# A change to a kernel

A Trainium2 kernel in Tile. Each change is traced through the code before it is run; then its result is given, and at the end why.

## The inputs

From the reference program:

~~~python
D_MODEL = 1024
BATCH = 1
SEQ = 512
DEPTH = 1
CHUNK = 64
Q_BLOCK = 128
HEAD_DIM = 64
H_DIFF = 4
H_FOX = 6
H_CHUNK = 6
N_PREV_CHUNKS = 8
REL_CLIP = 128
D_FF = 2816
CONV_WIDTH = 3
PLE_DIM = 256
EPS = 1e-6
NEG_INF = -1e30
W_DIFF = H_DIFF * HEAD_DIM
W_FOX = H_FOX * HEAD_DIM
W_CHUNK = H_CHUNK * HEAD_DIM
MIX_WIDTH = W_DIFF + W_FOX + W_CHUNK
IN_SIZES = (W_DIFF,) * 5 + (W_FOX,) * 3 + (H_FOX,) + (W_CHUNK,) * 3
IN_COLS = sum(IN_SIZES)
IN_SPLITS = tuple(int(c) for c in np.cumsum(IN_SIZES)[:-1])
ALIBI_SLOPES = tuple(2.0 ** (-8.0 * (h + 1) / H_DIFF) for h in range(H_DIFF))
kernel_name = "hymba_style_chunk_causal_hybrid_block"
_drawn_inputs = setup_inputs
def setup_inputs(seed: int = 0) -> dict:
    key = jax.random.key(seed)
    ks = jax.random.split(key, 20)
    f32 = jnp.float32
    nrm = lambda k, shape, s: jax.random.normal(k, shape, f32) * s
    gain = lambda k, shape: 1.0 + 0.05 * jax.random.normal(k, shape, f32)
    return {
        "x": jax.random.normal(ks[0], (BATCH, SEQ, D_MODEL), f32),
        "p": jax.random.normal(ks[1], (DEPTH, BATCH, SEQ, PLE_DIM), f32),
        "ln_mix": gain(ks[2], (DEPTH, D_MODEL)),
        "w_in": nrm(ks[3], (DEPTH, D_MODEL, IN_COLS), D_MODEL ** -0.5),
        "qk_gain": gain(ks[4], (DEPTH, 6, HEAD_DIM)),
        "lam_params": nrm(ks[5], (DEPTH, 4, HEAD_DIM), 0.1),
        "subln_gain": gain(ks[6], (DEPTH, HEAD_DIM)),
        "fgate_bias": jax.random.uniform(ks[7], (DEPTH, H_FOX), f32, 1.0, 4.0),
        "rel_bias": nrm(ks[8], (DEPTH, H_CHUNK, 2 * REL_CLIP + 1), 0.1),
        "w_out": nrm(ks[9], (DEPTH, MIX_WIDTH, D_MODEL), MIX_WIDTH ** -0.5),
        "ln_ffn": gain(ks[10], (DEPTH, D_MODEL)),
        "w_up": nrm(ks[11], (DEPTH, D_MODEL, 2 * D_FF), D_MODEL ** -0.5),
        "conv_w": nrm(ks[12], (DEPTH, CONV_WIDTH, 2 * D_FF), CONV_WIDTH ** -0.5),
        "conv_b": nrm(ks[13], (DEPTH, 2 * D_FF), 0.02),
        "w_down": nrm(ks[14], (DEPTH, D_FF, D_MODEL), D_FF ** -0.5),
        "ln_ple": gain(ks[15], (DEPTH, D_MODEL)),
        "w_ple_gate": nrm(ks[16], (DEPTH, D_MODEL, D_MODEL), D_MODEL ** -0.5),
        "w_ple_proj": nrm(ks[17], (DEPTH, PLE_DIM, D_MODEL), PLE_DIM ** -0.5),
    }
def setup_inputs(seed=0):
    import zlib
    import numpy as np
    out = dict(_drawn_inputs(seed))
    spreads = {}
    factors = {'subln_gain': 2.674, 'rel_bias': 8.0, 'conv_b': 4.475, 'ln_ple': 21.549}
    for name, (base, spread) in spreads.items():
        noise = np.random.default_rng([zlib.crc32(name.encode()), seed]).standard_normal(out[name].shape)
        drawn = base * np.exp(spread * noise) if base else spread * noise
        out[name] = __import__('jax').numpy.asarray(drawn.astype(out[name].dtype))
    for name, factor in factors.items():
        out[name] = (out[name] * factor).astype(out[name].dtype)
    return out
~~~

## The kernel

This version passes the check below.

~~~python
from contextlib import ExitStack
import concourse.bass as bass
import concourse.tile as tile
from concourse import mybir
from concourse.masks import make_identity
from concourse._compat import with_exitstack
F32 = mybir.dt.float32
F32R = mybir.dt.float32r
BF16 = mybir.dt.bfloat16
AF = mybir.ActivationFunctionType
ALU = mybir.AluOpType
AX = mybir.AxisListType
P = 128
D = 1024
S = 512
NT = S // P
KD = D // P
HD = 64
FF = 2816
NF = FF // P
PLE = 256
EPS = 1e-6
NEG = -1e30
CLIP = 128
NREL = 2 * CLIP + 1
LAM0 = 0.2
SLOPES = [2.0 ** (-8.0 * (h + 1) / 4) for h in range(4)]
IN_COLS = 3590
@with_exitstack
def kernel_body(ctx: ExitStack, tc: tile.TileContext, x, p, ln_mix, w_in, qk_gain,
                             lam_params, subln_gain, fgate_bias, rel_bias, w_out, ln_ffn, w_up,
                             conv_w, conv_b, w_down, ln_ple, w_ple_gate, w_ple_proj, out):
    nc = tc.nc
    x = x[0]
    p = p[0, 0]
    out = out[0]
    w_in, w_out, w_up, w_down = w_in[0], w_out[0], w_up[0], w_down[0]
    w_ple_gate, w_ple_proj = w_ple_gate[0], w_ple_proj[0]
    def f32(ap):
        return ap.bitcast(F32)
    cp = ctx.enter_context(tc.tile_pool(name="cp", bufs=1))
    dp = ctx.enter_context(tc.tile_pool(name="dp", bufs=1, space=bass.MemoryType.DRAM))
    ps = ctx.enter_context(tc.tile_pool(name="ps", bufs=1, space=bass.MemoryType.PSUM))
    def bank(tag, name):
        return ps.tile([P, 512], F32, tag=tag, bufs={"z": 2, "s": 2, "t": 3, "o": 1}[tag], name=name)
    Th = [cp.tile([P, 4, S], F32R, tag=f"Th{g}", name=f"Th{g}") for g in range(2)]
    Tl = [cp.tile([P, 4, S], F32R, tag=f"Tl{g}", name=f"Tl{g}") for g in range(2)]
    ident = cp.tile([P, P], F32, tag="ident", name="ident")
    make_identity(nc, ident)
    nhalf = cp.tile([P, 8], F32, tag="nhalf", name="nhalf")
    nc.vector.memset(nhalf, -0.5)
    onec = cp.tile([P, 1], F32, tag="onec", name="onec")
    nc.vector.memset(onec, 1.0)
    rstd = cp.tile([P, NT, 4], F32, tag="rstd", name="rstd")
    nc.scalar.preload_act_table_set("natural_log_exp_and_others")
    cols0 = cp.tile([P, 96], F32, tag="cols0", name="cols0")
    cols1 = cp.tile([P, 96], F32, tag="cols1", name="cols1")
    def load_gain(pool, tag, bufs, vec, name):
        g = pool.tile([P, D], F32, tag=tag, bufs=bufs, name=name)
        nc.sync.dma_start(out=g, in_=bass.AP(vec.tensor, vec.offset, [[0, P], [1, D]]))
        return g
    pi_cm = tc.tile_pool(name="pi", bufs=1)
    pi = pi_cm.__enter__()
    W = {"pool": pi, "n": 768, "raw": 3, "hi": 7, "lo": 7}
    def load_w(src_fn, n, name):
        wp, we = W["pool"], W["n"]
        raw = wp.tile([P, we], F32, tag="wraw", bufs=W["raw"], name=f"{name}_r")
        for dst, src in src_fn(raw):
            nc.sync.dma_start(out=dst, in_=src)
        hi = wp.tile([P, we], F32R, tag="whi", bufs=W["hi"], name=f"{name}_h")
        lo = wp.tile([P, we], F32R, tag="wlo", bufs=W["lo"], name=f"{name}_l")
        nc.scalar.copy(hi[:, :n], raw[:, :n])
        nc.vector.tensor_tensor(out=lo[:, :n], in0=raw[:, :n], in1=f32(hi[:, :n]), op=ALU.subtract)
        return hi, lo
    def load_rect(w, k0, nk, c0, ncol, name):
        rows = w[k0 * P : (k0 + nk) * P, c0 : c0 + ncol].rearrange("(k p) c -> p k c", p=P)
        def fn(raw):
            return [(raw[:, : nk * ncol].rearrange("p (k c) -> p k c", k=nk), rows)]
        hi, lo = load_w(fn, nk * ncol, name)
        v = lambda t: t[:, : nk * ncol].rearrange("p (k c) -> p k c", k=nk)
        return v(hi), v(lo)
    def mm3(acc, ah, al, bh, bl, first, last):
        nc.tensor.matmul(acc, ah, bh, start=first, stop=False)
        nc.tensor.matmul(acc, ah, bl, start=False, stop=False)
        nc.tensor.matmul(acc, al, bh, start=False, stop=last)
    def token_stats(t, src, junk):
        r = rstd[:, t, :]
        nc.scalar.activation(junk, src, AF.Square, accum_out=r[:, 0:1])
        nc.gpsimd.tensor_scalar(r[:, 1:2], r[:, 0:1], 1.0 / D, EPS, ALU.mult, ALU.add)
        nc.gpsimd.tensor_tensor(out=r[:, 2:3], in0=r[:, 1:2], in1=nhalf[:, 0:1], op=ALU.pow)
        nc.gpsimd.tensor_scalar(r[:, 3:4], r[:, 2:3], r[:, 2:3], 1.0 / HD, ALU.mult, ALU.mult)
    def norm_tile(t, src, gain, name, scaled, tmp):
        if scaled:
            token_stats(t, src, tmp(BF16, 2, f"{name}_sq{t}"))
        for g in range(2):
            hn = tmp(F32, 1, f"{name}_hn{t}_{g}")
            c = slice(g * S, (g + 1) * S)
            if scaled:
                nc.vector.scalar_tensor_tensor(hn, src[:, c], rstd[:, t, 2:3], gain[:, c], ALU.mult, ALU.mult)
            else:
                nc.vector.tensor_tensor(out=hn, in0=src[:, c], in1=gain[:, c], op=ALU.mult)
            pt = bank("t", f"{name}_t{t}_{g}")
            for k in range(4):
                nc.tensor.transpose(pt[:, k * P : (k + 1) * P], hn[:, k * P : (k + 1) * P], ident)
            v = pt.rearrange("p (k c) -> p k c", k=4)
            dh = Th[g][:, :, t * P : (t + 1) * P]
            dl = Tl[g][:, :, t * P : (t + 1) * P]
            nc.scalar.copy(dh, v)
            nc.vector.tensor_tensor(out=dl, in0=v, in1=f32(dh), op=ALU.subtract)
        if not scaled:
            token_stats(t, src, tmp(BF16, 2, f"{name}_sq{t}"))
    def tcol(T, k, t):
        return T[k // 4][:, k % 4, t * P : (t + 1) * P]
    p1 = tc.tile_pool(name="p1", bufs=1, side="right")
    ap = p1.__enter__()
    def in_w(c0, stride, ngrp, extra, name):
        n = ngrp * P + extra
        res = []
        for kk in range(KD // 2):
            def fn(raw):
                v = raw[:, : 2 * n].rearrange("p (k c) -> p k c", k=2)
                o = []
                for k in range(2):
                    src = bass.AP(w_in.tensor, w_in.offset + (2 * kk + k) * P * IN_COLS + c0,
                                  [[IN_COLS, P], [stride, ngrp], [1, P]])
                    o.append((v[:, k, 0 : ngrp * P].rearrange("p (g c) -> p g c", g=ngrp), src))
                if extra:
                    src = bass.AP(w_in.tensor, w_in.offset + 2 * kk * P * IN_COLS + 2432,
                                  [[IN_COLS, P], [P * IN_COLS, 2], [1, 6]])
                    o.append((v[:, :, ngrp * P : n], src))
                return o
            hi, lo = load_w(fn, 2 * n, f"{name}_{kk}")
            v = lambda t: t[:, : 2 * n].rearrange("p (k c) -> p k c", k=2)
            res.append((v(hi), v(lo)))
        return res, n
    def load_x(t):
        xt = ap.tile([P, D], F32, tag="o", bufs=4, name=f"x{t}")
        nc.sync.dma_start(out=xt, in_=x[t * P : (t + 1) * P, :])
        return xt
    xs = [load_x(0)]
    g_mix = load_gain(ap, "zn", 2, ln_mix[0], "g_mix")
    first_w = in_w(0, 512, 3, 0, "A0")
    for t in range(1, NT):
        xs.append(load_x(t))
    for t in range(NT):
        norm_tile(t, xs[t], g_mix, "n1", False,
                  lambda dt, m, n: ap.tile([P, S * m], dt, tag="opair", bufs=5, name=n))
    rows0 = ap.tile([P, P], F32, tag="e0", bufs=2, name="rows0")
    rows1 = ap.tile([P, P], F32, tag="e0", bufs=2, name="rows1")
    nc.gpsimd.memset(rows0, 0.0)
    nc.gpsimd.memset(rows1, 0.0)
    for j in range(2):
        nc.sync.dma_start(out=rows0[0:6, j * HD : (j + 1) * HD], in_=qk_gain[0])
        nc.sync.dma_start(out=rows0[6:7, j * HD : (j + 1) * HD], in_=subln_gain)
    nc.sync.dma_start(out=rows0[8:52, :], in_=conv_w[0, 0].rearrange("(f p) -> f p", p=P))
    nc.sync.dma_start(out=rows0[52:96, :], in_=conv_w[0, 1].rearrange("(f p) -> f p", p=P))
    nc.sync.dma_start(out=rows1[8:52, :], in_=conv_w[0, 2].rearrange("(f p) -> f p", p=P))
    nc.sync.dma_start(out=rows1[52:96, :], in_=conv_b[0].rearrange("(f p) -> f p", p=P))
    fgb = ap.tile([P, 6], F32, tag="fgb", name="fgb")
    nc.sync.dma_start(out=fgb, in_=bass.AP(fgate_bias.tensor, fgate_bias.offset, [[0, P], [1, 6]]))
    lam_t = ap.tile([P, 4, HD], F32, tag="e1", bufs=2, name="lam_t")
    nc.sync.dma_start(out=lam_t, in_=bass.AP(lam_params.tensor, lam_params.offset, [[0, P], [HD, 4], [1, HD]]))
    relt = ap.tile([6, NREL], F32, tag="e1", bufs=2, name="relt")
    nc.sync.dma_start(out=relt, in_=rel_bias[0])
    pc = bank("t", "pc")
    nc.tensor.transpose(pc[:, 0:P], rows0, ident)
    nc.tensor.transpose(pc[:, P : 2 * P], rows1, ident)
    nc.vector.tensor_copy(cols0, pc[:, 0:96])
    nc.vector.tensor_copy(cols1, pc[:, P : P + 96])
    gq = cp.tile([P, 8], F32, tag="gq", name="gq")
    nc.gpsimd.tensor_scalar(gq[:, 0:6], cols0[:, 0:6], HD ** -0.5, 1.0, ALU.mult, ALU.mult)
    nc.gpsimd.tensor_scalar(gq[:, 6:7], cols0[:, 6:7], 1.0 - LAM0, 1.0, ALU.mult, ALU.mult)
    lam_p = ap.tile([P, 2, HD], F32, tag="e0", bufs=2, name="lam_p")
    nc.vector.tensor_tensor(out=lam_p[:, 0, :], in0=lam_t[:, 0, :], in1=lam_t[:, 1, :], op=ALU.mult)
    nc.vector.tensor_tensor(out=lam_p[:, 1, :], in0=lam_t[:, 2, :], in1=lam_t[:, 3, :], op=ALU.mult)
    lam_s = ap.tile([P, 4], F32, tag="lams", name="lam_s")
    nc.vector.tensor_reduce(out=lam_s[:, 0:2], in_=lam_p, axis=AX.X, op=ALU.add)
    nc.scalar.activation(lam_s[:, 2:4], lam_s[:, 0:2], AF.Exp)
    nlam = ap.tile([P, 1], F32, tag="nlam", name="nlam")
    nc.vector.tensor_tensor(out=nlam, in0=lam_s[:, 3:4], in1=lam_s[:, 2:3], op=ALU.subtract)
    nc.gpsimd.tensor_scalar(nlam, nlam, -LAM0, 1.0, ALU.add, ALU.mult)
    EU = 640
    ec = ap.tile([6, EU - NREL], F32, tag="e2", bufs=2, name="ec")
    nc.vector.memset(ec, 0.0)
    nc.vector.tensor_scalar(ec, ec, relt[:, NREL - 1 : NREL], 1.0, ALU.add, ALU.mult)
    er = ap.tile([6, NREL], F32, tag="e2", bufs=2, name="er")
    rev = bass.AP(relt.tensor, relt.offset + NREL - 1, [relt.ap[0], [-1, NREL]])
    nc.vector.tensor_copy(er, rev)
    rel_d = dp.tile([6, EU], F32, tag="rel_d", name="rel_d")
    nc.sync.dma_start(out=rel_d[:, : EU - NREL], in_=ec)
    nc.sync.dma_start(out=rel_d[:, EU - NREL :], in_=er)
    rel_x = dp.tile([6, P, EU], F32, tag="rel_x", name="rel_x")
    nc.sync.dma_start(out=rel_x, in_=bass.AP(rel_d.tensor, rel_d.offset, [[EU, 6], [0, P], [1, EU]]))
    dist = ap.tile([P, S], F32, tag="fbias", bufs=3, name="dist")
    nc.gpsimd.iota(dist, [[-1, S]], base=384, channel_multiplier=1, allow_small_or_imprecise_dtypes=True)
    nc.vector.scalar_tensor_tensor(dist, dist, -1.0, dist, ALU.mult, ALU.max)
    bones = ap.tile([P, P], F32, tag="bones", name="bones")
    nc.gpsimd.memset(bones, 0.0)
    nc.gpsimd.memset(bones[0:HD, 0:HD], 1.0)
    nc.gpsimd.memset(bones[HD:P, HD:P], 1.0)
    fg = ap.tile([P, NT, P], F32, tag="fbias", bufs=3, name="fg")
    nc.vector.memset(fg, 0.0)
    def qk_zn(z, zn, t, name):
        sq = ap.tile([P, 2 * P], F32, tag="sq", bufs=1, name=f"{name}_sq{t}")
        nc.scalar.activation(sq, z[:, 0 : 2 * P], AF.Square)
        rs = ap.tile([P, 8], F32, tag="rs", bufs=3, name=f"{name}_rs{t}")
        nc.vector.tensor_reduce(out=rs[:, 0:4], in_=sq.rearrange("p (g c) -> p g c", c=HD), axis=AX.X, op=ALU.add)
        nc.gpsimd.tensor_scalar(rs[:, 0:4], rs[:, 0:4], rstd[:, t, 3:4], EPS, ALU.mult, ALU.add)
        nc.gpsimd.tensor_tensor(out=rs[:, 4:8], in0=rs[:, 0:4], in1=nhalf[:, 0:4], op=ALU.pow)
        nc.gpsimd.tensor_scalar(rs[:, 4:8], rs[:, 4:8], rstd[:, t, 2:3], 1.0, ALU.mult, ALU.mult)
        nc.vector.tensor_tensor(out=zn[:, t, :].rearrange("p (g c) -> p g c", c=HD),
                                in0=z[:, 0 : 2 * P].rearrange("p (g c) -> p g c", c=HD),
                                in1=rs[:, 4:8].unsqueeze(2).broadcast_to([P, 4, HD]), op=ALU.mult)
    def split_cols(zn, j, g, name):
        pt = bank("t", f"{name}_p")
        for t in range(NT):
            nc.tensor.transpose(pt[:, t * P : (t + 1) * P], zn[:, t, j * P : (j + 1) * P], ident)
        th = ap.tile([P, S], F32R, tag="qkh", bufs=6, name=f"{name}_h")
        tl = ap.tile([P, S], F32R, tag="qkl", bufs=6, name=f"{name}_l")
        nc.scalar.activation(th, pt, AF.Identity, scale=g)
        nc.vector.scalar_tensor_tensor(tl, pt, g, f32(th), ALU.mult, ALU.subtract)
        return th, tl
    def project(ws, n, t, acc):
        for k in range(KD):
            wh, wl = ws[k // 2]
            mm3(acc[:, :n], tcol(Th, k, t), tcol(Tl, k, t), wh[:, k % 2, :], wl[:, k % 2, :], k == 0, k == KD - 1)
    def in_pair(kind, i):
        name = f"{kind}{i}"
        if kind == "A":
            ws, n = first_w if i == 0 else in_w(i * P, 512, 3, 0, name)
        elif kind == "B":
            ws, n = in_w(1280 + i * P, 384, 3, 0, name)
        else:
            ws, n = in_w(2438 + i * P, 384, 3, 0, name)
        gi = {"A": 0, "B": 2, "C": 4}[kind]
        V = ap.tile([P, NT, 2 * P], F32R, tag="V", bufs=3, name=f"{name}_V")
        zn = ap.tile([P, NT, 2 * P], F32, tag="zn", bufs=2, name=f"{name}_zn")
        for t in range(NT):
            z = bank("z", f"{name}_z{t}")
            project(ws, n, t, z)
            vh = bass.AP(V.tensor, V[:, t, :].offset, [V.ap[0], [192, 2], [1, HD]])
            zv = z[:, 2 * P : 3 * P].rearrange("p (g c) -> p g c", c=HD)
            nc.scalar.activation(vh, zv, AF.Copy, scale=rstd[:, t, 2:3])
            nc.vector.scalar_tensor_tensor(V[:, t, HD : HD + P].rearrange("p (g c) -> p g c", c=HD), zv,
                                           rstd[:, t, 2:3], f32(vh), ALU.mult, ALU.subtract)
            qk_zn(z, zn, t, name)
        maps = [split_cols(zn, 0, gq[:, gi : gi + 1], f"{name}_q")
                + split_cols(zn, 1, cols0[:, gi + 1 : gi + 2], f"{name}_k")]
        if kind == "A":
            extra = 6 if i == 0 else 0
            ws, n = in_w(256 + i * P, 512, 2, extra, name + "b")
            zn = ap.tile([P, NT, 2 * P], F32, tag="zn", bufs=2, name=f"{name}_znb")
            for t in range(NT):
                z = bank("z", f"{name}_zb{t}")
                project(ws, n, t, z)
                if extra:
                    nc.vector.scalar_tensor_tensor(fg[:, t, 0:6], z[:, 2 * P : 2 * P + 6], rstd[:, t, 2:3], fgb,
                                                   ALU.mult, ALU.add)
                qk_zn(z, zn, t, name + "b")
            maps.append(split_cols(zn, 0, gq[:, 0:1], f"{name}_q2")
                        + split_cols(zn, 1, cols0[:, 1:2], f"{name}_k2"))
        return maps, V
    fk_d = dp.tile([6, S], F32, tag="fk_d", name="fk_d")
    fq = ap.tile([P, NT, 8], F32, tag="fq", name="fq")
    def forget_cumsum():
        xv = fg[:, :, 0:6]
        fa = ap.tile([P, NT, 6], F32, tag="fa", name="fa")
        nc.vector.scalar_tensor_tensor(fa, xv, -1.0, xv, ALU.mult, ALU.max)
        nc.scalar.activation(fa, fa, AF.Exp, scale=-1.0)
        nc.scalar.activation(fa, fa, AF.Ln, bias=onec)
        nc.vector.scalar_tensor_tensor(xv, xv, 0.0, fa, ALU.min, ALU.subtract)
        pf = bank("t", "pf")
        for t in range(NT):
            nc.tensor.transpose(pf[:, t * P : (t + 1) * P], fg[:, t, :], ident)
        fs = ap.tile([P, S], F32, tag="bias", bufs=3, name="fs")
        ones = ap.tile([P, S], F32, tag="bias", bufs=3, name="f_ones")
        nc.gpsimd.memset(ones, 1.0)
        nc.vector.tensor_tensor_scan(fs, ones, pf, 0.0, ALU.mult, ALU.add)
        nc.sync.dma_start(out=fk_d, in_=fs[0:6, :])
        pq = bank("t", "pq")
        for t in range(NT):
            nc.tensor.transpose(pq[:, t * P : (t + 1) * P], fs[:, t * P : (t + 1) * P], ident)
        nc.vector.tensor_copy(fq[:, :, 0:6], pq.rearrange("p (t c) -> p t c", t=NT)[:, :, 0:6])
    ptc = [[ap.tile([P, S], F32R, tag=f"ptc{a}{b}", name=f"ptc{a}{b}") for b in range(2)] for a in range(1)]
    for a in range(1):
        for b in range(2):
            nc.scalar.activation(ptc[a][b][:, 0:P], ident, AF.Copy, scale=0.0)
    head_no = [0]
    def head_bias(kind, hd):
        tb = ap.tile([P, S], F32, tag="bias", bufs=3, name=f"bias_{kind}{hd}")
        if kind == "A":
            nc.gpsimd.tensor_scalar(tb, dist, -SLOPES[hd], 1.0, ALU.mult, ALU.mult)
        elif kind == "C":
            src = bass.AP(rel_x.tensor, rel_x[hd].offset + P - 1, [[EU - 1, P], [1, S]])
            nc.sync.dma_start(out=tb, in_=src)
        else:
            nc.sync.dma_start(out=tb, in_=bass.AP(fk_d.tensor, fk_d[hd : hd + 1, :].offset, [[0, P], [1, S]]))
        if kind != "B":
            nc.gpsimd.memset(tb[0:HD, S - HD : S], NEG)
            return lambda qb: tb[:, S - (qb + 1) * P : S]
        def get(qb):
            L = (qb + 1) * P
            fb = ap.tile([P, S], F32, tag="fbias", bufs=3, name=f"fb_{hd}_{qb}")
            nc.gpsimd.tensor_scalar(fb[:, :L], tb[:, :L], -1.0, fq[:, qb, hd : hd + 1], ALU.mult, ALU.add)
            nc.gpsimd.affine_select(fb[:, qb * P : L], fb[:, qb * P : L], pattern=[[-1, P]],
                                    compare_op=ALU.is_ge, fill=NEG, base=0, channel_multiplier=1)
            return fb[:, :L]
        return get
    def softmax_map(m, base, qb, bias, name):
        L = (qb + 1) * P
        N = max(L, 256)
        qh, ql, kh, kl = (t[base : base + HD, :] for t in m)
        q0 = qb * P
        sp = bank("s", f"{name}_s")
        nc.tensor.matmul(sp[:, :N], qh[:, q0 : q0 + P], kh[:, :N], start=True, stop=False)
        nc.tensor.matmul(sp[:, :N], qh[:, q0 : q0 + P], kl[:, :N], start=False, stop=False)
        nc.tensor.matmul(sp[:, :N], ql[:, q0 : q0 + P], kh[:, :N], start=False, stop=True)
        e = ap.tile([P, L], F32, tag=f"e{qb}", bufs=2, name=f"{name}_e")
        st = ap.tile([P, 4], F32, tag="st", bufs=8, name=f"{name}_st")
        nc.vector.tensor_tensor_reduce(out=e, in0=sp[:, :L], in1=bias, scale=-1.0, scalar=3.0e38,
                                       op0=ALU.add, op1=ALU.min, accum_out=st[:, 0:1])
        nc.scalar.activation(e, e, AF.Exp, scale=-1.0, bias=st[:, 0:1], accum_out=st[:, 1:2])
        nc.vector.reciprocal(st[:, 2:3], st[:, 1:2])
        return e, st
    def attention(kind, i, maps, V):
        name = f"{kind}{i}"
        opair = ap.tile([P, S], F32, tag="opair", bufs=5, name=f"{name}_o")
        for hh in range(2):
            base = hh * HD
            hd = 2 * i + hh
            bias = head_bias(kind, hd)
            probs = []
            for qb in range(NT):
                L = (qb + 1) * P
                bq = bias(qb)
                e, st = softmax_map(maps[0], base, qb, bq, f"{name}_{hh}_{qb}")
                if kind == "A":
                    e2, st2 = softmax_map(maps[1], base, qb, bq, f"{name}_{hh}_{qb}b")
                    nc.gpsimd.tensor_scalar(e2, e2, st2[:, 2:3], nlam, ALU.mult, ALU.mult)
                    nc.vector.scalar_tensor_tensor(e, e, st[:, 2:3], e2, ALU.mult, ALU.add)
                else:
                    nc.gpsimd.tensor_scalar(e, e, st[:, 2:3], 1.0, ALU.mult, ALU.mult)
                probs.append(e)
            tiles = []
            cz = ptc[head_no[0] % len(ptc)]
            head_no[0] += 1
            for kb in range(2):
                n = (NT - kb) * P
                pt = bank("t", f"{name}_{hh}_pt{kb}")
                for qb in range(kb, NT):
                    nc.tensor.transpose(pt[:, (qb - kb) * P : (qb - kb + 1) * P], probs[qb][:, kb * P : (kb + 1) * P], ident)
                th = ap.tile([P, S], F32R, tag="pth", bufs=3, name=f"{name}_{hh}_pth{kb}")
                tl = ap.tile([P, S], F32R, tag="ptl", bufs=3, name=f"{name}_{hh}_ptl{kb}")
                nc.scalar.copy(th[:, :n], pt[:, :n])
                nc.vector.tensor_tensor(out=tl[:, :n], in0=pt[:, :n], in1=f32(th[:, :n]), op=ALU.subtract)
                tiles.append((th[:, :n], tl[:, :n]))
            pt = bank("t", f"{name}_{hh}_ptc")
            nc.tensor.transpose(pt[:, P : 2 * P], probs[3][:, 3 * P : 4 * P], ident)
            nc.tensor.transpose(pt[:, 2 * P : 3 * P], probs[2][:, 2 * P : 3 * P], ident)
            nc.tensor.transpose(pt[:, 3 * P : 4 * P], probs[3][:, 2 * P : 3 * P], ident)
            th, tl = cz
            nc.scalar.copy(th[:, P:], pt[:, P:])
            nc.vector.tensor_tensor(out=tl[:, P:], in0=pt[:, P:], in1=f32(th[:, P:]), op=ALU.subtract)
            tiles.append((th[:, 2 * P :], tl[:, 2 * P :]))
            tiles.append((th[:, : 2 * P], tl[:, : 2 * P]))
            po = bank("o", f"{name}_{hh}_po")
            for kb in range(NT):
                off = min(kb, 2) * P
                v = V[:, kb, hh * P : (hh + 1) * P]
                for j in range(2):
                    nc.tensor.matmul(po[:, off:], v, tiles[kb][j], start=kb == 0 and j == 0, stop=kb == 3 and j == 1)
            other = HD - base
            tmp = ap.tile([P, S], F32, tag="otmp", bufs=1, name=f"{name}_{hh}_ot")
            nc.scalar.copy(tmp[base : base + HD, :], po[other : other + HD, :])
            nc.vector.tensor_tensor(out=opair[base : base + HD, :], in0=po[base : base + HD, :],
                                    in1=tmp[base : base + HD, :], op=ALU.add)
        if kind == "A":
            sq = ap.tile([P, S], F32, tag="otmp", bufs=1, name=f"{name}_osq")
            nc.scalar.activation(sq, opair, AF.Square)
            pm = bank("o", f"{name}_pm")
            nc.tensor.matmul(pm, bones, sq, start=True, stop=True)
            mt = ap.tile([P, S], F32, tag="fbias", bufs=3, name=f"{name}_mt")
            nc.vector.tensor_scalar(mt, pm, 1.0 / HD, EPS, ALU.mult, ALU.add)
            y = ap.tile([P, S], F32, tag="fbias", bufs=3, name=f"{name}_y")
            nc.scalar.activation(y, mt, AF.Ln)
            nc.scalar.activation(y, y, AF.Exp, scale=-0.5)
            nc.vector.tensor_tensor(out=sq, in0=y, in1=y, op=ALU.mult)
            nc.vector.scalar_tensor_tensor(sq, sq, -0.5, mt, ALU.mult, ALU.mult)
            nc.vector.scalar_tensor_tensor(y, sq, 1.5, y, ALU.add, ALU.mult)
            nc.vector.scalar_tensor_tensor(opair, opair, gq[:, 6:7], y, ALU.mult, ALU.mult)
        return opair
    def split_o(k, opair):
        if k < 4:
            oh, ol = Th[0][:, k, :], Tl[0][:, k, :]
        else:
            o = ap.tile([P, 2, S], F32R, tag="o", bufs=4, name=f"o{k}")
            oh, ol = o[:, 0], o[:, 1]
        nc.scalar.copy(oh, opair)
        nc.vector.tensor_tensor(out=ol, in0=opair, in1=f32(oh), op=ALU.subtract)
        return oh, ol
    def out_proj(ks, oT, h):
        wts = {}
        for n in range(2):
            for k in range(ks[0], ks[-1], 2):
                hi, lo = load_rect(w_out, k, 2, n * S, S, f"wo{k}_{n}")
                wts[k], wts[k + 1] = (hi[:, 0], lo[:, 0]), (hi[:, 1], lo[:, 1])
            for t in range(NT):
                acc = bank("z", f"wo_{ks[0]}_{n}_{t}")
                for k in ks:
                    a, b = (o[:, t * P : (t + 1) * P] for o in oT[k])
                    mm3(acc, a, b, wts[k][0], wts[k][1], k == ks[0], k == ks[-1])
                hv = h[:, t, n * S : (n + 1) * S]
                nc.vector.tensor_tensor(out=hv, in0=hv, in1=acc, op=ALU.add)
    pairs = [("A", 0), ("A", 1), ("B", 0), ("B", 1), ("B", 2), ("C", 0), ("C", 1), ("C", 2)]
    oT = []
    cur = in_pair(*pairs[0])
    forget_cumsum()
    for n, pr in enumerate(pairs):
        o = attention(*pr, *cur)
        oT.append(o if n < 4 else split_o(n, o))
        if n + 1 < len(pairs):
            cur = in_pair(*pairs[n + 1])
        if n + 2 == len(pairs):
            pi_cm.__exit__(None, None, None)
            W.update(pool=ctx.enter_context(tc.tile_pool(name="w3", bufs=1, reuse_waits="tile")), n=1024, raw=3, hi=4, lo=4)
            h = W["pool"].tile([P, NT, D], F32, tag="h", name="h")
            for t in range(NT):
                nc.sync.dma_start(out=h[:, t, :], in_=x[t * P : (t + 1) * P, :])
    for k in range(4):
        oT[k] = split_o(k, oT[k])
    out_proj([0, 1, 2, 3], oT, h)
    out_proj([4, 5, 6, 7], oT, h)
    p1.__exit__(None, None, None)
    mp = ctx.enter_context(tc.tile_pool(name="mp", bufs=1, side="right", reuse_waits="tile"))
    def mtmp(dt, m, name):
        return mp.tile([P, S * m], dt, tag="conv", bufs=6, name=name)
    g_ffn = load_gain(mp, "gain", 1, ln_ffn[0], "g_ffn")
    for t in range(NT):
        norm_tile(t, h[:, t, :], g_ffn, "n2", True, mtmp)
    pproj = mp.tile([P, NT, D], F32, tag="pproj", name="pproj")
    def ple_proj():
        pT = []
        pin = mp.tile([P, NT, PLE], F32, tag="pin", name="pin")
        nc.sync.dma_start(out=pin, in_=p.rearrange("(t p) c -> p t c", p=P))
        for k in range(2):
            pt = bank("t", f"pT{k}")
            for t in range(NT):
                nc.tensor.transpose(pt[:, t * P : (t + 1) * P], pin[:, t, k * P : (k + 1) * P], ident)
            th = mp.tile([P, S], F32R, tag=f"pTh{k}", name=f"pTh{k}")
            tl = mp.tile([P, S], F32R, tag=f"pTl{k}", name=f"pTl{k}")
            nc.scalar.copy(th, pt)
            nc.vector.tensor_tensor(out=tl, in0=pt, in1=f32(th), op=ALU.subtract)
            pT.append((th, tl))
        for n in range(2):
            hi, lo = load_rect(w_ple_proj, 0, 2, n * S, S, f"wpp{n}")
            for t in range(NT):
                acc = bank("z", f"pp_{n}_{t}")
                for k in range(2):
                    a, b = (o[:, t * P : (t + 1) * P] for o in pT[k])
                    mm3(acc, a, b, hi[:, k], lo[:, k], k == 0, k == 1)
                nc.scalar.copy(pproj[:, t, n * S : (n + 1) * S], acc)
    def up_tile(f, halves):
        hi, lo = load_rect(w_up, 0, KD, f * P, P, f"wu{f}")
        u = bank("z" if f < NF else "s", f"u{f}")
        step = S // halves
        for a in range(halves):
            c = slice(a * step, (a + 1) * step)
            for k in range(KD):
                mm3(u[:, c], hi[:, k], lo[:, k], Th[k // 4][:, k % 4, c], Tl[k // 4][:, k % 4, c], k == 0, k == KD - 1)
        c = mp.tile([P, S], F32, tag="conv", bufs=6, name=f"c{f}")
        nc.scalar.activation(c, u, AF.Identity, scale=cols1[:, 8 + f : 9 + f], bias=cols1[:, 52 + f : 53 + f])
        nc.vector.scalar_tensor_tensor(c[:, 1:], u[:, : S - 1], cols0[:, 52 + f : 53 + f], c[:, 1:], ALU.mult, ALU.add)
        nc.vector.scalar_tensor_tensor(c[:, 2:], u[:, : S - 2], cols0[:, 8 + f : 9 + f], c[:, 2:], ALU.mult, ALU.add)
        return c
    def ff_tile(f, halves=1):
        cg = up_tile(f, halves)
        cv = up_tile(NF + f, halves)
        nc.scalar.activation(cg, cg, AF.Silu)
        nc.vector.tensor_tensor(out=cg, in0=cg, in1=cv, op=ALU.mult)
        gh = mp.tile([P, S], F32R, tag="gh", bufs=12, name=f"gh{f}")
        gl = mp.tile([P, S], F32R, tag="gl", bufs=12, name=f"gl{f}")
        nc.scalar.copy(gh, cg)
        nc.vector.tensor_tensor(out=gl, in0=cg, in1=f32(gh), op=ALU.subtract)
        return gh, gl
    def down(fs, gT):
        for n in range(2):
            accs = [bank("t" if t < 3 else "o", f"dn_{fs[0]}_{n}_{t}") for t in range(NT)]
            for f in fs:
                if (f - fs[0]) % 2 == 0:
                    hi, lo = load_rect(w_down, f, 2, n * S, S, f"wd{f}_{n}")
                j = (f - fs[0]) % 2
                for t in range(NT):
                    a, b = (g[:, t * P : (t + 1) * P] for g in gT[f])
                    mm3(accs[t], a, b, hi[:, j], lo[:, j], f == fs[0], f == fs[-1])
            for t in range(NT):
                hv = h[:, t, n * S : (n + 1) * S]
                nc.vector.tensor_tensor(out=hv, in0=hv, in1=accs[t], op=ALU.add)
    gT = {}
    for f in range(12):
        gT[f] = ff_tile(f, 2 if f < 1 else 1)
        if f == 2:
            ple_proj()
    down(list(range(12)), gT)
    for f in range(12, NF):
        gT[f] = ff_tile(f)
    down(list(range(12, NF)), gT)
    g_ple = load_gain(mp, "gain", 1, ln_ple[0], "g_ple")
    for t in range(NT):
        norm_tile(t, h[:, t, :], g_ple, "n3", False, mtmp)
    for n in range(2):
        ws = []
        for k in range(0, KD, 2):
            hi, lo = load_rect(w_ple_gate, k, 2, n * S, S, f"wg{k}_{n}")
            ws += [(hi[:, 0], lo[:, 0]), (hi[:, 1], lo[:, 1])]
        for t in range(NT):
            acc = bank("z", f"pg_{n}_{t}")
            for k in range(KD):
                mm3(acc, tcol(Th, k, t), tcol(Tl, k, t), ws[k][0], ws[k][1], k == 0, k == KD - 1)
            y = mp.tile([P, S], F32, tag="conv", bufs=6, name=f"y{n}_{t}")
            c = slice(n * S, (n + 1) * S)
            nc.scalar.activation(y, acc, AF.Sigmoid, scale=rstd[:, t, 2:3])
            nc.vector.tensor_tensor(out=y, in0=y, in1=pproj[:, t, c], op=ALU.mult)
            nc.vector.tensor_tensor(out=y, in0=y, in1=h[:, t, c], op=ALU.add)
            nc.sync.dma_start(out=out[t * P : (t + 1) * P, c], in_=y)
_INS = ['x', 'p', 'ln_mix', 'w_in', 'qk_gain', 'lam_params', 'subln_gain', 'fgate_bias', 'rel_bias',
        'w_out', 'ln_ffn', 'w_up', 'conv_w', 'conv_b', 'w_down', 'ln_ple', 'w_ple_gate', 'w_ple_proj']
_OUTS = [((1, 512, 1024), 'float32')]
def kernel(**inputs):
    import numpy as _np
    import concourse.bacc as _bacc
    import concourse.tile as _tile
    from concourse import mybir as _mybir
    from concourse.bass_utils import run_bass_kernel_spmd as _run
    nc = _bacc.Bacc("TRN2", target_bir_lowering=False, num_devices=1)
    arrays, args = {}, []
    for name in _INS:
        a = _np.ascontiguousarray(inputs[name])
        arrays[f"in_{name}_dram"] = a
        args.append(nc.dram_tensor(f"in_{name}_dram", a.shape, _mybir.dt.from_np(a.dtype), kind="ExternalInput").ap())
    for i, (shape, dtype) in enumerate(_OUTS):
        dt = _mybir.dt.from_np(_np.dtype(dtype))
        args.append(nc.dram_tensor(f"out_{i}_dram", shape, dt, kind="ExternalOutput").ap())
    with _tile.TileContext(nc, schedule_with_timeline_sim=True) as tc:
        kernel_body(tc, *args)
    r = _run(nc, [arrays], core_ids=[0])
    got = tuple(r.results[0][f"out_{i}_dram"] for i in range(len(_OUTS)))
    return got[0]
~~~

## The check

Each version is built for the chip and then run in the instruction-level simulator with its race detector on. The run must end, and the outputs must be finite and agree with the reference within bounds. A version can fail by a data race, a semaphore race, a deadlock, NaN or inf, wrong values, a read of memory that it has not written, or a refusal by the build. The simulator fills memory that was never written with NaN and refuses most reads of bytes that still belong to an earlier tile. Tile gives a tile its slot at its first write; tiles of one tag take their slots in the order in which the code first writes them, while other ready work may be reordered; a deadlock over slots is found when the kernel is built.

## Change 1, to the kernel above

~~~diff
--- before.py
+++ after.py
@@ -61,24 +61,23 @@
         return g
     pi_cm = tc.tile_pool(name="pi", bufs=1)
     pi = pi_cm.__enter__()
-    W = {"pool": pi, "n": 768, "raw": 3, "hi": 7, "lo": 7}
-    def load_w(src_fn, n, name):
+    W = {"pool": pi, "n": 768, "raw": 4, "hi": 8, "lo": 8}
+    def load_w(src_fn, nk, m, n, name):
         wp, we = W["pool"], W["n"]
         raw = wp.tile([P, we], F32, tag="wraw", bufs=W["raw"], name=f"{name}_r")
         for dst, src in src_fn(raw):
             nc.sync.dma_start(out=dst, in_=src)
         hi = wp.tile([P, we], F32R, tag="whi", bufs=W["hi"], name=f"{name}_h")
         lo = wp.tile([P, we], F32R, tag="wlo", bufs=W["lo"], name=f"{name}_l")
-        nc.scalar.copy(hi[:, :n], raw[:, :n])
-        nc.vector.tensor_tensor(out=lo[:, :n], in0=raw[:, :n], in1=f32(hi[:, :n]), op=ALU.subtract)
-        return hi, lo
+        hv, lv = (t[:, : nk * n].rearrange("p (k c) -> p k c", k=nk) for t in (hi, lo))
+        rv = raw[:, : nk * m].rearrange("p (k c) -> p k c", k=nk)
+        nc.scalar.copy(hv[:, :, :m], rv)
+        nc.vector.tensor_tensor(out=lv[:, :, :m], in0=rv, in1=f32(hv[:, :, :m]), op=ALU.subtract)
+        return hv, lv
     def load_rect(w, k0, nk, c0, ncol, name):
         rows = w[k0 * P : (k0 + nk) * P, c0 : c0 + ncol].rearrange("(k p) c -> p k c", p=P)
-        def fn(raw):
-            return [(raw[:, : nk * ncol].rearrange("p (k c) -> p k c", k=nk), rows)]
-        hi, lo = load_w(fn, nk * ncol, name)
-        v = lambda t: t[:, : nk * ncol].rearrange("p (k c) -> p k c", k=nk)
-        return v(hi), v(lo)
+        return load_w(lambda raw: [(raw[:, : nk * ncol].rearrange("p (k c) -> p k c", k=nk), rows)],
+                      nk, ncol, ncol, name)
     def mm3(acc, ah, al, bh, bl, first, last):
         nc.tensor.matmul(acc, ah, bh, start=first, stop=False)
         nc.tensor.matmul(acc, ah, bl, start=False, stop=False)
@@ -115,23 +114,19 @@
     ap = p1.__enter__()
     def in_w(c0, stride, ngrp, extra, name):
         n = ngrp * P + extra
+        m = ngrp * P
         res = []
         for kk in range(KD // 2):
             def fn(raw):
-                v = raw[:, : 2 * n].rearrange("p (k c) -> p k c", k=2)
-                o = []
-                for k in range(2):
-                    src = bass.AP(w_in.tensor, w_in.offset + (2 * kk + k) * P * IN_COLS + c0,
-                                  [[IN_COLS, P], [stride, ngrp], [1, P]])
-                    o.append((v[:, k, 0 : ngrp * P].rearrange("p (g c) -> p g c", g=ngrp), src))
-                if extra:
-                    src = bass.AP(w_in.tensor, w_in.offset + 2 * kk * P * IN_COLS + 2432,
-                                  [[IN_COLS, P], [P * IN_COLS, 2], [1, 6]])
-                    o.append((v[:, :, ngrp * P : n], src))
-                return o
-            hi, lo = load_w(fn, 2 * n, f"{name}_{kk}")
-            v = lambda t: t[:, : 2 * n].rearrange("p (k c) -> p k c", k=2)
-            res.append((v(hi), v(lo)))
+                src = bass.AP(w_in.tensor, w_in.offset + 2 * kk * P * IN_COLS + c0,
+                              [[IN_COLS, P], [P * IN_COLS, 2], [stride, ngrp], [1, P]])
+                return [(raw[:, : 2 * m].rearrange("p (k g c) -> p k g c", k=2, g=ngrp), src)]
+            hi, lo = load_w(fn, 2, m, n, f"{name}_{kk}")
+            if extra:
+                src = wfg[:, 2 * kk : 2 * kk + 2, :]
+                nc.scalar.copy(hi[:, :, m:n], src)
+                nc.vector.tensor_tensor(out=lo[:, :, m:n], in0=src, in1=f32(hi[:, :, m:n]), op=ALU.subtract)
+            res.append((hi, lo))
         return res, n
     def load_x(t):
         xt = ap.tile([P, D], F32, tag="o", bufs=4, name=f"x{t}")
@@ -180,17 +175,18 @@
     nc.vector.tensor_tensor(out=nlam, in0=lam_s[:, 3:4], in1=lam_s[:, 2:3], op=ALU.subtract)
     nc.gpsimd.tensor_scalar(nlam, nlam, -LAM0, 1.0, ALU.add, ALU.mult)
     EU = 640
-    ec = ap.tile([6, EU - NREL], F32, tag="e2", bufs=2, name="ec")
-    nc.vector.memset(ec, 0.0)
-    nc.vector.tensor_scalar(ec, ec, relt[:, NREL - 1 : NREL], 1.0, ALU.add, ALU.mult)
-    er = ap.tile([6, NREL], F32, tag="e2", bufs=2, name="er")
-    rev = bass.AP(relt.tensor, relt.offset + NREL - 1, [relt.ap[0], [-1, NREL]])
-    nc.vector.tensor_copy(er, rev)
-    rel_d = dp.tile([6, EU], F32, tag="rel_d", name="rel_d")
-    nc.sync.dma_start(out=rel_d[:, : EU - NREL], in_=ec)
-    nc.sync.dma_start(out=rel_d[:, EU - NREL :], in_=er)
-    rel_x = dp.tile([6, P, EU], F32, tag="rel_x", name="rel_x")
-    nc.sync.dma_start(out=rel_x, in_=bass.AP(rel_d.tensor, rel_d.offset, [[EU, 6], [0, P], [1, EU]]))
+    rel_x = dp.tile([6, P, 640], F32, tag="rel_x", name="rel_x")
+    def rel_tables():
+        ec = ap.tile([6, EU - NREL], F32, tag="e2", bufs=2, name="ec")
+        nc.vector.memset(ec, 0.0)
+        nc.vector.tensor_scalar(ec, ec, relt[:, NREL - 1 : NREL], 1.0, ALU.add, ALU.mult)
+        er = ap.tile([6, NREL], F32, tag="e2", bufs=2, name="er")
+        rev = bass.AP(relt.tensor, relt.offset + NREL - 1, [relt.ap[0], [-1, NREL]])
+        nc.vector.tensor_copy(er, rev)
+        rel_d = dp.tile([6, EU], F32, tag="rel_d", name="rel_d")
+        nc.sync.dma_start(out=rel_d[:, : EU - NREL], in_=ec)
+        nc.sync.dma_start(out=rel_d[:, EU - NREL :], in_=er)
+        nc.sync.dma_start(out=rel_x, in_=bass.AP(rel_d.tensor, rel_d.offset, [[EU, 6], [0, P], [1, EU]]))
     dist = ap.tile([P, S], F32, tag="fbias", bufs=3, name="dist")
     nc.gpsimd.iota(dist, [[-1, S]], base=384, channel_multiplier=1, allow_small_or_imprecise_dtypes=True)
     nc.vector.scalar_tensor_tensor(dist, dist, -1.0, dist, ALU.mult, ALU.max)
@@ -198,6 +194,8 @@
     nc.gpsimd.memset(bones, 0.0)
     nc.gpsimd.memset(bones[0:HD, 0:HD], 1.0)
     nc.gpsimd.memset(bones[HD:P, HD:P], 1.0)
+    wfg = ap.tile([P, KD, 6], F32, tag="wfg", name="wfg")
+    nc.sync.dma_start(out=wfg, in_=w_in[:, 2432:2438].rearrange("(k p) c -> p k c", p=P))
     fg = ap.tile([P, NT, P], F32, tag="fbias", bufs=3, name="fg")
     nc.vector.memset(fg, 0.0)
     def qk_zn(z, zn, t, name):
@@ -420,6 +418,8 @@
         oT.append(o if n < 4 else split_o(n, o))
         if n + 1 < len(pairs):
             cur = in_pair(*pairs[n + 1])
+        if n == 1:
+            rel_tables()
         if n + 2 == len(pairs):
             pi_cm.__exit__(None, None, None)
             W.update(pool=ctx.enter_context(tc.tile_pool(name="w3", bufs=1, reuse_waits="tile")), n=1024, raw=3, hi=4, lo=4)
~~~

### Trace

1. The hunks in order.
 - `W` goes from raw 3, hi 7, lo 7 to 4, 8, 8 in `pi`. `load_w` takes `nk, m, n` and returns 3-D views. `load_rect` passes m = n = ncol.
 - `in_w` issues one DMA per kk with a 4-D pattern. The six gate columns come from `wfg` through a ScalarE copy and a VectorE subtract.
 - `ec`, `er` (tag e2), `rel_d` and the `rel_x` write move into `rel_tables()`. The `rel_x` tile is still made early.
 - `wfg` [128, 8, 6] is a new tile in `ap`, with one DMA.
 - `rel_tables()` is called in the pairs loop at n == 1, after `in_pair("B", 0)` is written.

2. `load_w` shapes. For A0, n = m = 384, so raw[:, :768] is viewed as 2 x 384 and fills the 768-wide tile. For A0b, ngrp = 2 gives m = 256 and n = 262. Raw holds 512 packed columns, and hi is viewed as 2 x 262 = 524 <= 768. The copy writes `hv[:, :, :256]`, and the extra copy writes 256:262 for both k. `project` reads `wh[:, k % 2, :]`, 262 wide, and every column has a writer. For `load_rect` with nk = 8, ncol = 128, the 1024 columns fit the w3 width of 1024.

3. Source of the merged DMA. The offset `2 * kk * P * IN_COLS + c0` with second dim `[P * IN_COLS, 2]` gives rows (2kk + k) * 128, the same addresses as the two removed copies. The destination partition is dim 0, with 128 partitions, and later dims step inside the partition. The last dim is contiguous. For kk = 3, k = 1 the rows are 896..1023, in bounds.

4. `wfg`. Could it be read before it exists? `first_w = in_w(0, 512, 3, 0, "A0")` has extra = 0 and never touches the name. The first use is A0b inside `in_pair`, called after `wfg` is bound and its DMA written. Row (k p) maps to `wfg[p, k, :]`, so `wfg[:, 2*kk : 2*kk+2, :]` matches. Both operands are in SBUF, legal for ScalarE and VectorE.

5. Space, per partition, since three slots of 3072 B are added.
 - `cp`: 32768 (Th, Tl) + 512 + 32 + 32 + 64 + 768 + 32 = 34208.
 - `pi`: 20 x 3072 = 61440.
 - `ap`: o 16384, zn 8192, opair 10240, e0 1024, e1 2 x 1056 = 2112, e2 3072, e3 4096, fbias 6144, bias 6144, bones 512, sq 1024, rs 96, qkh and qkl 24576, V 12288, ptc 4096, pth and ptl 12288, otmp 2048, st 256, small tiles (fgb, lams, nlam, fq, fa) 320, wfg 192. Sum 115104.
 - Total 210752 against 208 KiB = 212992, the usable size the Trainium skill's SBUF page gives after the descriptor scratch. It fits with about 2,100 B left.
 - The w3 phase needs 11 x 4096 + h 16384 = 61440 in the place of `pi`, the same number. Only wfg's 192 B is new at that point.

6. `rel_x` readers. Kind C heads read it from pair n = 5 on. The write is placed at n == 1, before them in code, and the dependence is tracked through the tile. No stale read arises there.

7. What the move does to the lifetime of `relt`. The line is `relt = ap.tile([6, NREL], F32, tag="e1", bufs=2, name="relt")`. Tag e1 has two slots. Its first tiles are lam_t (slot 0) and relt (slot 1). Formerly relt's last readers were `nc.vector.tensor_scalar(ec, ec, relt[...])` and `nc.vector.tensor_copy(er, rev)`, both ahead of any attention. Now both stand after A0, A1 and `in_pair("B", 0)`. Question: does anything before that point need relt's slot?

8. Softmax tiles use `tag=f"e{qb}"`, so qb = 1 shares e1. In `attention("A", 0)`, hh = 0:
 - qb = 0 takes two e0 slots: rows0 and rows1 are done, and lam_p is released after its reduce.
 - qb = 1, map 0: `A0_0_1_e` takes lam_t's slot, free after the two lam_p products.
 - qb = 1, map 1: `A0_0_1b_e` needs the other slot, relt's.
 Could it instead take the slot of `A0_0_1_e`? That tile is read by `nc.vector.scalar_tensor_tensor(e, e, st[:, 2:3], e2, ...)`, which needs e2, and then by the transposes of `probs[1]`. It cannot be free before `A0_0_1b_e` has been written. So relt must be released first.

9. Can the scheduler pull `rel_tables` forward, since the memset of `ec` has no data inputs? `ec` has tag e2 and is first written in code order behind every earlier e2 tile: the qb = 2 tiles of A0 and A1, eight of them. The first is `A0_0_2_e`, written by a `tensor_tensor_reduce` that also writes `accum_out=st[:, 0:1]`. Tag st is first written in order too, and the st tile before it belongs to `A0_0_1b`, whose first writer is the same instruction that writes `A0_0_1b_e`, now blocked. So `A0_0_2_e` cannot be written either.

10. Is the st link needed for the cycle? Without it, two qb = 2 tiles of hh = 0 could fill e2, but the third needs one freed. Before the hh = 1 tiles at qb = 2 come `A0_1_1_e` and its scores, held behind e1's in-order first writes at `A0_0_1b_e`. The st chain closes it sooner, and e1 also closes it.

11. `er` does not escape: it is an e2 tile after `ec`, so its copy from relt waits on the same queue of tiles. The cycle is: `A0_0_1b_e` waits for relt's release; relt's release waits for the reads writing `ec` and `er`; `ec` waits for `A0_0_2_e` and its successors; `A0_0_2_e` waits for `A0_0_1b_e`'s instruction through st. More `pi` slots change nothing here.

12. Weighing. Shapes, addresses, `wfg` and the space sum hold. The slot cycle is independent of timing: it contains only slot counts and first-write order, and it is met in the first head of the first pair. The forecast is a deadlock over tag e1, found while the kernel is scheduled at build, before any value is computed.

Verdict before the run: it deadlocks (chance of passing: 3 in 100).

### Result

The version deadlocked.

~~~text
DeadlockException: Deadlock detected!
Tile bias_A3_1361 (needed by I-1362, InstTensorScalarPtr from kernel.py::290) is waiting for a slot of tag 'bias' of pool 'p1' (bufs=3); all of that tag's slots are held by bias_A0_634, bias_A1_752, bias_A2_1243.
Tile A0_0_1b_e_670 (needed by I-672, InstCustomDveAnt from kernel.py::318) is waiting for a slot of tag 'e1' of pool 'p1' (bufs=2); all of that tag's slots are held by A0_0_1_e_661, relt_228.
Tile A0_0_2b_s_686 (needed by I-687, InstMatmult from kernel.py::313) is waiting for a slot of tag 's' of pool 'ps' (bufs=2); all of that tag's slots are held by A0_0_1b_s_666, A0_0_2_s_677.
Tile B2_0_h_2261 (needed by I-2263, InstTensorCopy from kernel.py::74) is waiting for a slot of tag 'whi' of pool 'pi' (bufs=8); all of that tag's slots are held by B0_0_h_1494, B0_1_h_1500, B0_2_h_1506, B0_3_h_1512, B1_0_h_1882, B1_1_h_1888, B1_2_h_1894, B1_3_h_1900.
Tile C0_0_r_2641 (needed by I-2642, InstDMACopy from kernel.py::69) is waiting for a slot of tag 'wraw' of pool 'pi' (bufs=4); all of that tag's slots are held by B2_0_r_2259, B2_1_r_2265, B2_2_r_2271, B2_3_r_2277.
Tile B0_zn_1517 (needed by I-1552, InstTensorTensor from kernel.py::209) is waiting for a slot of tag 'zn' of pool 'p1' (bufs=2); all of that tag's slots are held by A1_zn_908, A1_znb_1091.
Tile B0_z2_1588 (needed by I-1589, InstMatmult from kernel.py::82) is waiting for a slot of tag 'z' of pool 'ps' (bufs=2); all of that tag's slots are held by B0_z0_1518, B0_z1_1553.
If the tiles on a line above must be live at the same time, raise bufs= for their tag or give some of them another tag.
  line 543, in kernel: with _tile.TileContext(nc, schedule_with_timeline_sim=True) as tc:
~~~

## Trying a fix

Step 8 found this fault: `A0_0_1b_e_670` waits for tag `e1` (bufs=2), held by `A0_0_1_e_661` and `relt_228`. Creating and loading `relt` inside `rel_tables()` puts its first write behind the e1 tiles of A0 and A1, without another slot.

~~~diff
--- before.py
+++ after.py
@@ -156,6 +156,4 @@
     lam_t = ap.tile([P, 4, HD], F32, tag="e1", bufs=2, name="lam_t")
     nc.sync.dma_start(out=lam_t, in_=bass.AP(lam_params.tensor, lam_params.offset, [[0, P], [HD, 4], [1, HD]]))
-    relt = ap.tile([6, NREL], F32, tag="e1", bufs=2, name="relt")
-    nc.sync.dma_start(out=relt, in_=rel_bias[0])
     pc = bank("t", "pc")
     nc.tensor.transpose(pc[:, 0:P], rows0, ident)
@@ -178,4 +176,6 @@
     rel_x = dp.tile([6, P, 640], F32, tag="rel_x", name="rel_x")
     def rel_tables():
+        relt = ap.tile([6, NREL], F32, tag="e1", bufs=2, name="relt")
+        nc.sync.dma_start(out=relt, in_=rel_bias[0])
         ec = ap.tile([6, EU - NREL], F32, tag="e2", bufs=2, name="ec")
         nc.vector.memset(ec, 0.0)
~~~

During A0 and A1 both e1 slots serve probability tiles. `relt` then waits only for earlier e1 tiles, and `ec` and `er` only for earlier e2 tiles, none of which needs the tables. Their reads and the two writes of `rel_d` release them before B0 needs the slots. Space stays at 210752 B of about 208 KiB. The remaining risk is a slot or space fault that this deadlock hid, which seems small. Chance of passing: 89 in 100.

The patched version was refused by the build.

~~~text
ValueError: Unable to balance aps with more than 3 dims for APs A0_0_r_90 and in_w_in_dram with shapes [128, 6, 1, 128] and [128, 2, 3, 128]; aps [[768, 128], [128, 6], [1, 1], [1, 128]] and [[3590, 128], [459520, 2], [512, 3], [1, 128]]
  Generated at kernel.py:69
  line 543, in kernel: with _tile.TileContext(nc, schedule_with_timeline_sim=True) as tc:
~~~

### A second try, on top of the first

The deadlock is gone, so the first cause was right; it had hidden a refusal by the build. The message, from kernel.py:69, the `nc.sync.dma_start(out=dst, in_=src)` of `load_w`, names `A0_0_r_90`. The change's 4-D `src` in `in_w` brings it about. Its steps 459520 (128 x 3590) and 512 with counts 2 and 3 do not merge, since 3 x 512 is 1536, while the tile's row merges to 6 blocks of 128. The source thus keeps four dims, and more than 3 cannot be balanced. The k step of 459520 also stays unmerged for stride 384 and for two groups, so every `in_w` call has the slip. A repair has to supply at most three dims per DMA: one DMA per k into its m packed columns, leaving `load_w`, `wfg` and the slot counts alone.

~~~diff
--- before.py
+++ after.py
@@ -119,7 +119,10 @@
         for kk in range(KD // 2):
             def fn(raw):
-                src = bass.AP(w_in.tensor, w_in.offset + 2 * kk * P * IN_COLS + c0,
-                              [[IN_COLS, P], [P * IN_COLS, 2], [stride, ngrp], [1, P]])
-                return [(raw[:, : 2 * m].rearrange("p (k g c) -> p k g c", k=2, g=ngrp), src)]
+                o = []
+                for k in range(2):
+                    src = bass.AP(w_in.tensor, w_in.offset + (2 * kk + k) * P * IN_COLS + c0,
+                                  [[IN_COLS, P], [stride, ngrp], [1, P]])
+                    o.append((raw[:, k * m : (k + 1) * m].rearrange("p (g c) -> p g c", g=ngrp), src))
+                return o
             hi, lo = load_w(fn, 2, m, n, f"{name}_{kk}")
             if extra:
~~~

Each source now has three dims, the form in which the passing kernel loaded these groups. The two destinations cover columns 0 to 2m - 1 without a gap, so the 3-D split in `load_w` reads only written bytes. The `wfg` load and `load_rect` also have three dims. Slots and the 210752 B do not change. The added DMAs alter the schedule, and values were never computed, so a late slot fault or wrong values stay possible but unlikely. Chance of passing: 91 in 100.

The patched version passed the check.

The run confirms both repairs together in the simulator; nothing was run on a chip. The patch cures the deadlock and the refused access pattern. It gives up the merged weight DMA and `relt`'s early load, but keeps `wfg`, the extra slots and the late tables, none of which was tested alone. Another place to mend is `relt`'s tag: one of its own would keep its load early, for some of the spare space.

## Why change 1 failed

The check's rules decide the first fault: a slot is given at first write, in code order within a tag. In the original kernel `relt`'s readers preceded every attention tile, which protected the shared tag. The second rule comes from the build's refusal: a DMA whose access patterns keep more than three dims after merging cannot be balanced. The original kernel issued one copy per k, and that protected it.

On a chip. The build stops while the instructions are being ordered, so no program exists and nothing reaches a chip.

The trace in hindsight. The forecast of a deadlock was right, and step 8 decided it. Steps 9 to 11 close the cycle. The count of eight qb = 2 tiles holds (2 pairs, 2 heads, 2 maps), and so do step 5's 210752 B and about 2,100 B spare, which the patched version keeps.

Step 12 is loose in one phrase: "it contains only slot counts and first-write order". The cycle also contains data reads, as step 11 itself lists.

Step 3 got the addresses of the merged DMA right, but did not ask whether its four dims could be lowered. The deadlock hid that fault, and the first try's run showed it. The final pass settles the values of the patched version, not those of the merged form, which never ran.

To carry over. When a change moves the readers of a tile to a later place, list every tile of the same tag first written in between, computed tags such as `f"e{qb}"` included, and check that a slot is left without that tile's release, or that the release waits for none of them. For the latter, check whether the moved readers themselves write tiles of a tag queued behind those. When a change merges DMAs, count the dims that remain on each side after merging, as well as checking the addresses.
